# A change to a kernel

A Trainium2 kernel in raw Bass. Each change is traced through the code before it is run; then its result is given, and at the end why.

## The inputs

From the reference program:

~~~python
D_MODEL = 1024
BATCH = 1
SEQ = 1024
DEPTH = 1
RET_HEADS = 4
RET_DK = 128
RET_DV = 256
GLA_HEADS = 4
GLA_DK = 128
GLA_DV = 256
GLA_GATE_RANK = 16
GLA_GATE_NORMALIZER = 16.0
CHUNK = 128
N_BRANCHES = 2
N_EXPERTS = 16
EC_CAPACITY_FACTOR = 2
D_FF = 2816
ROPE_THETA = 10000.0
NORM_EPS = 1e-6
RET_QK = RET_HEADS * RET_DK
RET_V = RET_HEADS * RET_DV
GLA_QK = GLA_HEADS * GLA_DK
GLA_V = GLA_HEADS * GLA_DV
IN_SPLITS = (RET_QK, RET_QK, RET_V, RET_V,
             GLA_QK, GLA_QK, GLA_V, GLA_V, 2 * GLA_GATE_RANK,
             N_BRANCHES * D_MODEL)
D_IN = sum(IN_SPLITS)
kernel_name = 'hybrid_retention_gla_ec_moe_encoder'
_drawn_inputs = setup_inputs
def setup_inputs(seed: int = 0) -> dict:
    key = jax.random.key(seed)
    ks = jax.random.split(key, 24)
    L, D = DEPTH, D_MODEL
    f32 = jnp.float32
    def dense(k, shape, fan_in):
        return jax.random.normal(k, shape, f32) * fan_in ** -0.5
    def gain(k, shape):
        return 1.0 + 0.02 * jax.random.normal(k, shape, f32)
    gamma0 = 1.0 - 2.0 ** (-5.0 - np.arange(RET_HEADS))
    logit0 = jnp.asarray(np.log(gamma0) - np.log1p(-gamma0), f32)
    return {
        'x': jax.random.normal(ks[0], (BATCH, SEQ, D), f32),
        'positions': jnp.broadcast_to(jnp.arange(SEQ, dtype=jnp.int32), (BATCH, SEQ)),
        'norm_mix': gain(ks[1], (L, D)),
        'w_in': dense(ks[2], (L, D, D_IN), D),
        'ret_decay_fwd': logit0 + 0.05 * jax.random.normal(ks[3], (L, RET_HEADS), f32),
        'ret_decay_bwd': logit0 + 0.05 * jax.random.normal(ks[4], (L, RET_HEADS), f32),
        'ret_norm': gain(ks[5], (L, RET_V)),
        'gla_gate_w_fwd': dense(ks[6], (L, GLA_GATE_RANK, GLA_QK), GLA_GATE_RANK),
        'gla_gate_b_fwd': 0.1 * jax.random.normal(ks[7], (L, GLA_QK), f32),
        'gla_gate_w_bwd': dense(ks[8], (L, GLA_GATE_RANK, GLA_QK), GLA_GATE_RANK),
        'gla_gate_b_bwd': 0.1 * jax.random.normal(ks[9], (L, GLA_QK), f32),
        'gla_norm': gain(ks[10], (L, GLA_V)),
        'w_branch_ret': dense(ks[11], (L, RET_V, D), RET_V),
        'w_branch_gla': dense(ks[12], (L, GLA_V, D), GLA_V),
        'w_out': dense(ks[13], (L, D, D), D),
        'norm_ffn': gain(ks[14], (L, D)),
        'w_router': dense(ks[15], (L, D, N_EXPERTS), D),
        'w_gate': dense(ks[16], (L, N_EXPERTS, D, D_FF), D),
        'w_up': dense(ks[17], (L, N_EXPERTS, D, D_FF), D),
        'w_down': dense(ks[18], (L, N_EXPERTS, D_FF, D), D_FF),
        'norm_final': gain(ks[19], (D,)),
    }
def setup_inputs(seed=0):
    import zlib
    import numpy as np
    out = dict(_drawn_inputs(seed))
    spreads = {}
    factors = {'ret_norm': 5.868,
     'gla_gate_b_fwd': 4.179,
     'gla_gate_b_bwd': 4.279,
     'gla_norm': 6.069,
     'norm_ffn': 3.961,
     'norm_final': 2.833}
    for name, (base, spread) in spreads.items():
        noise = np.random.default_rng([zlib.crc32(name.encode()), seed]).standard_normal(out[name].shape)
        drawn = base * np.exp(spread * noise) if base else spread * noise
        out[name] = jnp.asarray(drawn.astype(out[name].dtype))
    for name, factor in factors.items():
        out[name] = (out[name] * factor).astype(out[name].dtype)
    return out
~~~

## The kernel

This version passes the check below. Parts that the changes do not touch are left out, as marked.

~~~python
import itertools
from contextlib import ExitStack
import numpy as np
import concourse.bass as bass
from concourse import mybir
ALU = mybir.AluOpType
ACT = mybir.ActivationFunctionType
F32 = mybir.dt.float32
F32R = mybir.dt.float32r
I32 = mybir.dt.int32
U32 = mybir.dt.uint32
AX_X = mybir.AxisListType.X
P = 128
SEQ = 1024
D = 1024
NT = SEQ // P
KC = D // P
HEADS = 4
DK = 128
# ... lines 20 to 25 left out
QK_SCALE = DK ** -0.5
# ... lines 27 to 31 left out
C_IDENT, C_AHEAD, C_BEHIND, C_ROW = 0, 128, 256, 384
C_UPTO, C_AFTER = 640, 768
C_INV_FREQ, C_COL, C_EPS, C_CHUNK, C_ONE = 896, 897, 899, 900, 901
N_CONST = 904
# ... lines 36 to 53 left out
class Chain:
# ... lines 55 to 58 left out
    def mark(self, ins):
        self.n += 1
        ins.then_inc(self.sem, 1)
# ... lines 62 to 72 left out
def product(nc, out, x, w, x_at, w_at, chunks=KC, start=True, stop=True):
    for kc in range(chunks):
        for xi, wi in ((0, 0), (0, 1), (1, 0)):
            last = nc.tensor.matmul(out, x_at(x[xi], kc), w_at(w[wi], kc),
                                    start=start and kc == 0 and (xi, wi) == (0, 0),
                                    stop=stop and kc == chunks - 1 and (xi, wi) == (1, 0))
    return last
def mixer(nc, sems, x_in, x, consts, norm_mix, w_in, decay, ret_norm, positions, gate_w, gate_b, gla_norm, w_branches,
          w_out, norm_ffn, w_router, cst, store, affinity, sums, x_mid, h_mid):
    HD, SLOTS, RAW = 2 * HEADS, 3, 2
# ... lines 83 to 88 stand in the diff
        return ((0, 0), (1, 0), (0, 1), (1, 1)) if hd == 0 else ((0, 0), (0, 1), (1, 0), (1, 1))
    def middle_of(hd):
        if hd + 1 < HD:
            fill = [("A", hd + 1, i) for i in range(4)]
        else:
            fill = [("R", 0, i) for i in range(4)]
        s = [("S", hd, i) for i in range(NT - 1)]
        z = [("Z", hd + 1, i) for i in range(4)]
        if hd == 0:
            return [fill[0], *s[0:2], fill[1], *s[2:4], fill[2], *s[4:7], fill[3]]
        if HEADS <= hd + 1 < HD:
            return [*s[0:2], fill[0], *s[2:4], fill[1], *s[4:6], z[0], fill[2], s[6], z[1], fill[3], *z[2:4]]
# ... lines 101 to 107 stand in the diff
            units += [("E", hd - 1, u) for u in range(16)]
            blocks += [("E", hd - 1, 0), ("B", hd, 0), ("B", hd, 1), ("E", hd - 1, 1)]
        else:
            blocks += [("B", hd, 0), ("B", hd, 1)]
        if hd + 1 < HD:
            units += [("A", hd + 1, i) for i in range(4)]
            blocks += [("A", hd + 1, 0), ("A", hd + 1, 1)]
        else:
            units += [("R", 0, u) for u in range(4)]
            blocks += [("R", 0, 0), ("R", 0, 1)]
        units += [("C", hd, i) for i in range(4)]
# ... lines 119 to 149 left out
    with ExitStack() as ctx:
        sb = lambda n, s, d=F32: ctx.enter_context(nc.sbuf_tensor(f"m_{n}", s, d))
        sem = lambda n: sems.enter_context(nc.semaphore(f"m_{n}"))
        psum = lambda n, s: ctx.enter_context(nc.psum_tensor(f"m_{n}", s, F32))
# ... lines 154 to 157 left out
        hT = [sb(f"hT{k}", [P, KC, SEQ], F32R) for k in range(2)]
        hT_at = nc.sbuf_base - 8 * KC * SEQ
        area = sb("area", [P, 20992])
        area_at = nc.sbuf_base - 4 * 20992
# ... lines 162 to 165 left out
        stage_at = nc.sbuf_base - 4 * 4 * HALF
# ... lines 167 to 169 left out
        gains = [sb(f"gain{b}", [P, KC]) for b in range(2)]
        mix_gain = sb("mix_gain", [P, KC])
        ffn_gain = sb("ffn_gain", [P, KC])
        router = sb("router", [P, KC, EXPERTS])
        stat = sb("stat", [P, 6, NT])
# ... lines 175 to 182 left out
        logit = sb("logit", [P, NT, EXPERTS])
        peak = sb("peak", [P, 3, NT])
        proj = [psum(f"proj{b}", [P, HALF]) for b in range(2)]
        work = [psum(f"work{b}", [P, HALF]) for b in range(2)]
        out = psum("out", [P, NT, DV])
# ... lines 188 to 195 stand in the diff
        tmp = at("tmp", area_at, 4096, [P, 2, SEQ])
        qd = at("qd", area_at, 6144, [P, 2, SEQ])
        kd = at("kd", area_at, 8192, [P, 2, SEQ])
        qw = at("qw", area_at, 10240, [P, 2, SEQ])
        kw = at("kw", area_at, 12288, [P, NT, 2, DK])
        o_n = at("o_n", area_at, 12288, [P, NT, DV])
        v_sb = at("v", area_at, 14336, [P, NT, DV])
        probs_ret = at("probs_ret", area_at, 4096, [P, NT, P])
        probs_gla = at("probs_gla", area_at, 6144, [P, NT, P])
        states = at("states", area_at, 17408, [P, 2, NT - 1, DV])
        oT = [at(f"oT{k}", area_at, 16384 + 2048 * k, [P, 2, SEQ], F32R) for k in range(2)]
        rows = at("rows", area_at, 7168, [P, HEADS, 2, P])
        dists = at("dists", area_at, 9216, [P, HEADS, P])
        x_sb = at("x", area_at, 12288, [P, NT, D])
# ... lines 210 to 220 left out
        ident = cst[:, C_IDENT:C_IDENT + P]
        const_in = sem("const_in")
        gain_in = sem("gain_in")
        ones_ready = sem("ones_ready")
# ... lines 225 to 233 left out
        x_normed = sem("x_normed")
        h_high = sem("h_high")
        proj_done = sem("proj_done")
        proj_taken = [sem(f"proj_taken{b}") for b in range(2)]
        work_done = sem("work_done")
# ... lines 239 to 257 left out
        r_in = [sem(f"r_in{j}") for j in range(KC)]
# ... lines 259 to 293 left out
        def proj_bank(u):
            return proj[nth_unit[u] % 2]
        def work_bank(u):
            if u[0] == "N":
                n = nth_work[u] % 6
                return work[n][:] if n < 2 else out[:, 2 * n - 4:2 * n - 2, :].rearrange("p a e -> p (a e)")
            return work[nth_work[u] % 2]
        def wait_proj(eng, u):
            eng.wait_ge(proj_done, nth_unit[u] + 1)
        def wait_work(eng, u):
            eng.wait_ge(work_done, nth_work[u] + 1)
        def wait_proj_taken(eng, u):
            eng.wait_ge(proj_taken[nth_unit[u] % 2], nth_unit[u] // 2 + 1)
        def wait_work_taken(eng, u):
            eng.wait_ge(work_taken[nth_work[u] % 2], nth_work[u] // 2 + 1)
        def proj_took(ins, u):
            ins.then_inc(proj_taken[nth_unit[u] % 2], 1)
        def work_took(ins, u):
            ins.then_inc(work_taken[nth_work[u] % 2], 1)
        def wait_slot_free(eng, n):
# ... lines 314 to 319 left out
            if kind == "A":
                last = max(k for k, (w, _) in enumerate(qk_order(hd)) if w == i)
                wait_proj(eng, ("A", hd, last))
# ... lines 323 to 326 left out
            elif kind == "L":
                wait_proj(eng, ("L", 0, 1))
# ... lines 329 to 352 left out
        def _(sp):
            w = w_in[0].rearrange("(c p) n -> p c n", p=P)
            def load(n):
                kind, hd, i = blocks[n]
                b, h = hd // HEADS, hd % HEADS
                if n >= RAW:
                    sp.wait_ge(w_split, n - RAW + 1)
# ... lines 360 to 365 left out
                elif kind == "O":
                    c = 1 if hd == 2 else 0
                    src = w_out[0][2 * P * i:2 * P * (i + 1), c * HALF:(c + 1) * HALF
                                   ].rearrange("(c p) n -> p c n", p=P)
                elif kind == "L":
                    src = w[:, :, GATE_A:GATE_A + RANKS]
                else:
                    if kind == "A":
                        c0 = ((RET_Q, GLA_Q)[b], (RET_K, GLA_K)[b])[i] + h * DK
                    elif kind == "C":
                        c0 = (RET_G, GLA_G)[b] + h * DV + i * P
                    else:
                        c0 = GATE_LOGITS + (D if kind == "G" else 0) + i * P
                    src = w[:, :, c0:c0 + P]
# ... lines 380 to 391 stand in the diff
            sp.dma_start(pos_i[:], positions.to_broadcast([P, SEQ])).then_inc(table_in, 16)
            for k in range(2):
                sp.dma_start(lg[:, k, :], decay[k].to_broadcast([P, HEADS])).then_inc(table_in, 16)
            for b, gain in enumerate((ret_norm, gla_norm)):
                sp.dma_start(gains[b][:], gain).then_inc(small_in, 16)
            sp.dma_start(router[:], w_router[0].rearrange("(c p) n -> p c n", p=P)).then_inc(small_in, 16)
            with nc.allow_non_contiguous_dma(reason="a column of gains"):
                sp.dma_start(ffn_gain[:], norm_ffn[0].rearrange("(c p) -> p c", p=P)).then_inc(small_in, 16)
            for n in range(2, len(blocks)):
                load(n)
            for t in range(NT):
                sp.wait_ge(mid_taken, NT + t + 1)
                sp.dma_start(x_mid[t * P:(t + 1) * P, :], x_t[:, t, :]).then_inc(x_stored, 16)
                sp.wait_ge(h_normed, t + 1)
                sp.dma_start(h_mid[t * P:(t + 1) * P, :], h2[:, t % 4]).then_inc(h_stored[t % 4], 16)
        @block.gpsimd
        def _(pool):
# ... lines 409 to 445 left out
            for u in range(16):
# ... lines 447 to 451 left out
                if u == 3:
                    pool.dma_start(gain_row[:], norm_ffn.to_broadcast([P, D])).then_inc(row_in, 16)
# ... lines 454 to 457 left out
        def _(act):
            chain = Chain(act, act_chain)
            split = itertools.count()
            def split_high():
                n = next(split)
                act.wait_ge(w_loaded[n % RAW], 16 * (n // RAW + 1))
                wait_slot_free(act, n)
                nc.scalar.activation(part_block(n, 0), raw_block(n), ACT.Copy).then_inc(w_high, 1)
            def square(t):
                act.wait_ge(x_in[t], 16)
                if t:
                    act.wait_ge(x_squared, t)
                nc.scalar.activation(junk[:], x_sb[:, t, :], ACT.Square, accum_out=stat[:, 0, t:t + 1]
                                     ).then_inc(x_squared, 1)
            def root(g):
# ... lines 473 to 485 stand in the diff
                at = slice(half * HALF, half * HALF + HALF)
                scale, h0 = 1.0 if w else QK_SCALE, DK // 2
                wait_proj(act, u)
                nc.scalar.activation(swapped_sb[0:h0, 2 * w + half, :], proj_bank(u)[h0:DK, :], ACT.Copy, scale=scale)
                nc.scalar.activation(swapped_sb[h0:DK, 2 * w + half, :], proj_bank(u)[0:h0, :], ACT.Copy, scale=scale
                                     ).then_inc(swapped, 1)
                proj_took(nc.scalar.activation((qd, kd)[w][:, 0, at], proj_bank(u)[:], ACT.Copy, scale=scale), u)
            def take_qk(hd, i):
                u = ("A", hd, i)
                w, half = qk_order(hd)[i]
                at = slice(half * HALF, half * HALF + HALF)
                scale = 1.0 if w else QK_SCALE
# ... lines 498 to 510 left out
            def take_rank(half):
                u = ("L", 0, half)
                wait_proj(act, u)
                nc.scalar.activation(low_stack[0:STACKED, half * HALF:(half + 1) * HALF], proj_bank(u)[0:STACKED, :],
                                     ACT.Copy).then_inc(low_high, 1)
# ... lines 516 to 534 left out
            def high_of_flip(hd, i):
# ... lines 536 to 538 left out
                nc.scalar.activation(oT[0][:, i // 2, at], lit_sb[:, n % 4], ACT.Copy).then_inc(o_high, 1)
            def take_keys(hd):
                for i in range(2):
# ... lines 542 to 544 left out
                    for k in range(2):
                        ins = nc.scalar.activation(kw[:, 4 * i:4 * i + 4, k, :], src, ACT.Copy,
                                                   scale=cols[:, hd, k:k + 1])
                    work_took(ins, u)
            def read_gate(hd, i):
# ... lines 550 to 553 left out
                ins = nc.scalar.activation(tmp[:, i // 2, (i % 2) * HALF:(i % 2) * HALF + HALF], work_bank(u)[:], ACT.Abs)
# ... lines 555 to 558 left out
                else:
                    ins.then_inc(z_read, 1)
            def exp_near(hd, k, of_keys):
# ... lines 562 to 566 left out
                else:
                    nc.scalar.activation(kd[:, k, :], tmp[:, k, :], ACT.Exp, scale=-1.0).then_inc(exp_done, 1)
# ... lines 569 to 573 left out
                    nc.scalar.activation(dec_gla[:, k, :],
                                         curve[:, k, :].rearrange("p (n i) -> p n i", i=P)[:, :, last], ACT.Exp)
                else:
                    nc.scalar.activation(tmp[:, k, :], tmp[:, k, :], ACT.Exp).then_inc(exp_done, 1)
            act.wait_ge(ones_ready, 1)
# ... lines 579 to 611 stand in the diff
            nc.scalar.activation(lt[:, 0], lt[:, 0], ACT.Ln, bias=1.0).then_inc(act_tables, 1)
            take_rank(0)
            take_first_qk(2)
            split_high()
            split_high()
            take_first_qk(3)
# ... lines 618 to 620 left out
            nc.scalar.activation(dec_ret[:], lt[:, 3], ACT.Exp, scale=float(P))
            for k in range(2):
                nc.scalar.activation(cols[:, :, k], lt[:, 3, k, :], ACT.Exp, scale=cst[:, C_COL + k:C_COL + k + 1])
            for h in range(HEADS):
                for k in range(2):
                    ins = nc.scalar.activation(rows[:, h, k, :], cst[:, C_ROW + k * P:C_ROW + (k + 1) * P], ACT.Exp,
                                               scale=lt[:, 3, k, h:h + 1])
            ins.then_inc(act_tables, 1)
# ... lines 629 to 695 left out
            def high_of_merged(i):
                act.wait_ge(gated, i + 1)
                at = slice((i % 2) * HALF, (i % 2) * HALF + HALF)
                nc.scalar.activation(mT[0][:, i // 2, at], gla_sum[:, i % 4], ACT.Copy).then_inc(m_high, 1)
# ... lines 700 to 706 left out
            def square_mid(t, c):
# ... lines 708 to 710 left out
                nc.scalar.activation(lit_sb[:, 0], x_t[:, t, c * HALF:(c + 1) * HALF], ACT.Square,
                                     accum_out=stat[:, c, t:t + 1]).then_inc(mid_squared, 1)
# ... lines 713 to 718 left out
            def root_mid(g):
                act.wait_ge(mid_meaned, g + 1)
                at = slice(*MID_GROUPS[g])
                nc.scalar.activation(stat[:, 2, at], stat[:, 3, at], ACT.Sqrt).then_inc(mid_rooted, 1)
# ... lines 723 to 734 left out
            def exp_of(part):
                act.wait_ge(shifted, part + 1)
                nc.scalar.activation(logit[:, SOFT[part], :], logit[:, SOFT[part], :], ACT.Exp).then_inc(exped, 1)
# ... lines 738 to 754 left out
            for b in range(2):
                u = ("T", 0, b)
                wait_work(act, u)
                nc.scalar.activation(affinity[32 * b:32 * b + EXPERTS, :], work_bank(u)[0:EXPERTS, :], ACT.Copy)
        @block.vector
        def _(dve):
            chain = Chain(dve, dve_chain)
            split = itertools.count()
            def split_low():
                n = next(split)
                dve.wait_ge(w_high, n + 1)
                nc.vector.tensor_tensor(part_block(n, 1), raw_block(n), part_block(n, 0), ALU.subtract
                                        ).then_inc(w_split, 1)
            def root_of_x(g):
                at = slice(*GROUPS[g])
                dve.wait_ge(x_squared, GROUPS[g][1])
                nc.vector.tensor_scalar(stat[:, 3, at], stat[:, 0, at], 1.0 / D, EPS, ALU.mult, ALU.add
# ... lines 772 to 787 stand in the diff
                for half in range(2):
                    wait_proj_taken(dve, ("A", 0, qk_order(0).index((w, half))))
                nc.vector.tensor_tensor(dst, dst, curve[:, 0, :], ALU.mult)
                chain.link(nc.vector.tensor_tensor(other, other, curve[:, 1, :], ALU.mult))
                nc.vector.tensor_tensor(dst, dst, other, ALU.add).then_inc(roped, 2)
            def rope(hd, i):
                u = ("A", hd, i)
                w, half = qk_order(hd)[i]
                at = slice(half * HALF, half * HALF + HALF)
                dst = (qd, kd)[w][:, 0, at]
                dve.wait_ge(swapped, 4 * hd + i + 1)
                proj_took(nc.vector.scalar_tensor_tensor(out=dst, in0=proj_bank(u)[:], scalar=1.0 if w else QK_SCALE,
# ... lines 800 to 819 left out
            def take_scores(hd, part):
# ... lines 821 to 830 left out
                for i in (2 * part, 2 * part + 1):
# ... lines 832 to 834 left out
                    for k, c in enumerate((C_UPTO, C_AFTER)):
                        mask = cst[:, c:c + P].bitcast(U32).unsqueeze(1).to_broadcast([P, 2, P])
                        ins = nc.vector.copy_predicated(probs_of(hd)[:, 2 * i:2 * i + 2, :], mask, src[:, :, k, :])
# ... lines 838 to 855 left out
            def sum_gate(k):
                one = cst[:, C_ONE:C_ONE + 1].to_broadcast([P, P])
                for n in range(NT):
                    to, of = curve[:, k, n * P:(n + 1) * P], tmp[:, k, n * P:(n + 1) * P]
                    if k:
                        to, of = to[:, ::-1], of[:, ::-1]
                    ins = nc.vector.tensor_tensor_scan(to, one, of, 0.0, ALU.mult, ALU.add)
                chain.mark(ins)
            def middle(k):
                chain.wait()
                mid = P // 2 if k == 0 else P // 2 - 1
                nc.vector.tensor_tensor(diff(k), cum(k), cum(k)[:, :, mid:mid + 1].to_broadcast([P, NT, P]),
                                        ALU.subtract).then_inc(diff_done, 1)
            def weigh_near(hd, k):
                dve.wait_ge(exp_done, 4 * (hd - HEADS) + k + 1)
                last = P - 1 if k == 0 else 0
                nc.vector.tensor_tensor(diff(k), cum(k)[:, :, last:last + 1].to_broadcast([P, NT, P]), cum(k),
                                        ALU.subtract).then_inc(diff_done, 1)
# ... lines 874 to 879 left out
            def weigh_rows(hd):
# ... lines 881 to 883 left out
                for k in range(2):
                    ins = nc.vector.tensor_tensor(qw[:, k, :].rearrange("p (n i) -> p n i", i=P),
                                                  qd[:, 0, :].rearrange("p (n i) -> p n i", i=P),
                                                  rows[:, hd:hd + 1, k, :].to_broadcast([P, NT, P]), ALU.mult)
                ins.then_inc(q_weighted, 1)
# ... lines 889 to 905 left out
            def head_norm(hd):
                dve.wait_ge(rooted, hd + 1)
                inverse_root(nc, chain, small[:, 2, :], small[:, 1, :], small[:, 0, :], small[:, 3, :])
                for n in range(NT):
                    if is_ret(hd):
                        ins = nc.vector.tensor_scalar(o_n[:, n, :], out[:, n, :], mv[:, n, 0:1], small[:, 2, n:n + 1],
                                                      ALU.subtract, ALU.mult)
                    else:
                        ins = nc.vector.tensor_scalar(o_n[:, n, :], out[:, n, :], small[:, 2, n:n + 1], None, ALU.mult)
                    if n % 2:
                        ins.then_inc(out_normed, 1)
# ... lines 917 to 949 left out
            def low_of_merged(i):
                at = (slice(None), i // 2, slice((i % 2) * HALF, (i % 2) * HALF + HALF))
                dve.wait_ge(m_high, i + 1)
                nc.vector.tensor_tensor(mT[1][at], gla_sum[:, i % 4], mT[0][at], ALU.subtract).then_inc(m_split, 1)
# ... lines 954 to 976 left out
            def decay_rates():
                chain.link(nc.vector.tensor_scalar(lt[:, 1], lg[:], 0.0, None, ALU.min))
                dve.wait_ge(act_tables, 1)
                chain.link(nc.vector.tensor_tensor(lt[:, 3], lt[:, 1], lt[:, 0], ALU.subtract))
                for h in range(HEADS):
                    chain.link(nc.vector.tensor_scalar(dists[:, h, :], cst[:, C_AHEAD:C_AHEAD + P], lt[:, 3, 0, h:h + 1],
                                                       None, ALU.mult))
                    ins = nc.vector.scalar_tensor_tensor(out=dists[:, h, :], in0=cst[:, C_BEHIND:C_BEHIND + P],
                                                         scalar=lt[:, 3, 1, h:h + 1], in1=dists[:, h, :],
                                                         op0=ALU.mult, op1=ALU.add)
                ins.then_inc(tables_done, 1)
            def low_of_rank(half):
                u = ("L", 0, half)
                dve.wait_ge(low_high, half + 1)
                at = (slice(RANKS, 2 * RANKS), slice(half * HALF, (half + 1) * HALF))
                proj_took(nc.vector.tensor_tensor(low_stack[at], proj_bank(u)[RANKS:2 * RANKS, :], low_stack[at],
# ... lines 993 to 1023 stand in the diff
            split_low()
            decay_rates()
            split_low()
            low_of_rank(1)
# ... lines 1028 to 1035 left out
            nc.vector.tensor_scalar(low_stack[STACKED:P, :], whole_rows[STACKED:P, :].to_broadcast([P - STACKED, SEQ]),
# ... lines 1037 to 1179 left out
            def share_of_sum(part):
                at, n = SOFT[part], SOFT[part].stop - SOFT[part].start
                dve.wait_ge(exped, part + 1)
# ... lines 1183 to 1207 left out
        def _(pe):
            def part(b):
                pe.wait_ge(w_split, nth_block[b] + 1)
                return w_part[slot_of[nth_block[b]]]
            def begin_proj(u):
                n = nth_unit[u]
                if n >= 2:
                    pe.wait_ge(proj_taken[n % 2], n // 2)
                return proj[n % 2]
            def begin_work(u):
                n, behind = nth_work[u], 6 if u[0] == "N" else 2
                if n >= behind:
                    pe.wait_ge(work_taken[n % 2], (n - behind) // 2 + 1)
# ... lines 1221 to 1278 stand in the diff
                product(nc, dst[0:STACKED, :], w, hT, lambda a, kc: a[:, kc * STACKED:(kc + 1) * STACKED],
                        lambda a, kc: a[:, kc, half * HALF:(half + 1) * HALF]).then_inc(proj_done, 1)
            def project_v(hd, t):
                lower, upper = part(("B", hd, 0)), part(("B", hd, 1))
                if hd and t % 2 == 0:
                    pe.wait_ge(out_normed, 4 * (hd - 1) + t // 2 + 1)
                for kb, w in enumerate((lower, upper)):
                    last = product(nc, out[:, t, :], hT, w, lambda a, kc: a[:, 4 * kb + kc, t * P:(t + 1) * P],
                                   lambda a, kc: a[:, kc * DV:(kc + 1) * DV], chunks=4, start=kb == 0, stop=kb == 1)
                last.then_inc(v_done, 1)
            def branch(hd, i):
                u, e, half, j = ("E", hd, i), i // 8, (i % 8) // 4, i % 4
                w, dst = part(("E", hd, e)), begin_proj(u)
                if i in (0, 4):
                    pe.wait_ge(lit_used, nth_lit["C", hd, 2 + half] + 1)
                product(nc, dst[:], w, oT, lambda a, kc: a[:, kc * HALF + j * P:kc * HALF + (j + 1) * P],
                        lambda a, kc: a[:, kc, half * HALF:(half + 1) * HALF], chunks=2).then_inc(proj_done, 1)
            def turn_keys(hd, i):
# ... lines 1297 to 1309 left out
                last.then_inc(work_done, 1)
            def score(hd, i):
# ... lines 1312 to 1324 left out
                last.then_inc(work_done, 1)
            def state(hd, i):
# ... lines 1327 to 1334 left out
                last.then_inc(work_done, 1)
# ... lines 1336 to 1351 left out
            def turn_gate(hd, i):
                k, half, h = i // 2, i % 2, hd - HEADS
                if hd == HEADS:
                    if i == 0:
                        pe.wait_ge(gates_split, 2)
                    wait_proj_taken(pe, ("L", 0, half))
                nc.tensor.matmul(begin_work(("Z", hd, i))[:], gate_stack[k][:, h * DK:(h + 1) * DK],
                                 low_stack[:, half * HALF:(half + 1) * HALF], start=True, stop=True).then_inc(work_done, 1)
            def flip(hd, i):
                e, half = i // 2, i % 2
                pe.wait_ge(out_normed, 4 * hd + 2 * half + 2)
                dst = begin_work(("F", hd, i))
                for n in range(4):
                    last = nc.tensor.transpose(dst[:, n * P:(n + 1) * P], o_n[:, 4 * half + n, e * P:(e + 1) * P], ident)
# ... lines 1366 to 1379 stand in the diff
                    for t in range(6):
                        branch(hd - 1, 2 * t)
                        branch(hd - 1, 2 * t + 1)
                        if t:
                            project_v(hd, t - 1)
# ... lines 1385 to 1456 left out
            def turn_mid(t, c):
# ... lines 1458 to 1460 left out
                for n in range(4):
                    kc = 4 * c + n
                    last = nc.tensor.transpose(dst[:, n * P:(n + 1) * P], x_t[:, t, kc * P:(kc + 1) * P], ident)
                last.then_inc(work_done, 1)
# ... lines 1465 to 1504 left out
            turn_shares(0, range(4)).then_inc(work_done, 1)
# ... lines 1506 to 1509 left out
            turn_shares(1, (6, 7)).then_inc(work_done, 1)
    return stored
def experts(nc, sems, mid_stored, affinity, store, cst, x_mid, h_mid, w_gate, w_up, w_down, norm_final, out):
    WIDE = (1024, 1024, 768)
    FIRST = (0, 1024, 2048)
    TILES = len(WIDE)
    BLOCKS = [w // P for w in WIDE]
    RAW, PARTS, AHEAD = 9, 4, 3
    SLOT = 2 * D
# ... lines 1519 to 1521 left out
        at, found = 0, []
# ... lines 1523 to 1527 left out
    for kind, i in (("gate", 0), ("up", 0), ("gate", 1), ("up", 1), ("down", 0), ("gate", 2), ("up", 2),
                    ("down", 1), ("down", 2)):
# ... lines 1530 to 1533 left out
    for k, (kind, i, _, _) in enumerate(order):
# ... lines 1535 to 1539 left out
    def size(k):
        kind, i, _, n = order[k]
# ... lines 1542 to 1544 left out
    with ExitStack() as ctx:
        sb = lambda n, s, d=F32: ctx.enter_context(nc.sbuf_tensor(f"e_{n}", s, d))
        sem = lambda n: sems.enter_context(nc.semaphore(f"e_{n}"))
        psum = lambda n, s: ctx.enter_context(nc.psum_tensor(f"e_{n}", s, F32))
        raw = [sb(f"raw{s}", [P, SLOT]) for s in range(RAW)]
        part = [[sb(f"part{s}{k}", [P, SLOT], F32R) for k in range(2)] for s in range(PARTS)]
# ... lines 1551 to 1568 left out
        stat = sb("stat", [P, 5, NT + 1])
# ... lines 1570 to 1574 left out
        gate_ps = psum("gate_ps", [P, 2, 512])
# ... lines 1576 to 1616 left out
        gain_in = sem("gain_in")
# ... lines 1618 to 1626 left out
        ident = cst[:, C_IDENT:C_IDENT + P]
# ... lines 1628 to 1637 left out
        def _(sp):
            def load(e, k):
# ... lines 1640 to 1649 left out
                sp.dma_start(dst, src).then_inc(raw_in[k % RAW], 16)
            for s, n in mid_stored:
                sp.wait_ge(s, n)
            for k in range(RAW):
                load(0, k)
            def body(e, last):
                for k in range(UNITS - RAW if last else UNITS):
                    sp.wait_ge(w_split, UNITS * e + k + 1)
                    load(e + (k + RAW) // UNITS, (k + RAW) % UNITS)
                if last:
                    for m in range(1, NT // 2):
                        sp.wait_ge(w_split, UNITS * LAST + UNITS - RAW + m)
# ... lines 1662 to 1664 left out
            sp.wait_ge(gathered, 16)
            loop(sp, body)
            for t in range(EARLY, NT):
                sp.wait_ge(normed, t + 1)
                sp.dma_start(out[0, t * P:(t + 1) * P, :], x_tile(t)).then_inc(out_stored, 16)
            sp.wait_ge(out_stored, 16 * (NT - EARLY))
        @block.gpsimd
        def _(pool):
# ... lines 1673 to 1687 left out
            def body(e, last):
                if last:
# ... lines 1690 to 1692 left out
                    pool.dma_start(gain_row[:], norm_final.unsqueeze(0).to_broadcast([P, D])).then_inc(gain_in, 16)
# ... lines 1694 to 1719 left out
        def _(act):
            act.sem_inc(y_taken, 1)
            act.sem_inc(silu_done, 1)
            def split_high(e, k):
                n = UNITS * e + k
                act.wait_ge(raw_in[k % RAW], 16 * (UNITS // RAW) * e + 16 * (k // RAW + 1))
                act.wait_ge(unit_done, n + 1)
                nc.scalar.activation(part[k % PARTS][0][:, 0:size(k)], raw[k % RAW][:, 0:size(k)], ACT.Copy
                                     ).then_inc(w_high, 1)
            def x_part(e, u):
                act.wait_ge(x_turned, 2 * e + u + 1)
                nc.scalar.activation(xgT[0][:, 4 * u:4 * u + 4, :], turn[u][:], ACT.Copy).then_inc(x_high, 1)
# ... lines 1732 to 1735 left out
            nc.scalar.activation(pair[SECOND:ROWS, 0, :], top[SECOND:ROWS, ::-1], ACT.Copy).then_inc(chosen, 1)
# ... lines 1737 to 1747 left out
            def root(g):
                first, end = END_GROUPS[g]
                act.wait_ge(meaned, g + 1)
                nc.scalar.activation(stat[:, 1, first:end], stat[:, 3, first:end], ACT.Sqrt).then_inc(rooted, 1)
            def body(e, last):
                for p in range(UNITS):
                    for i in range(TILES):
                        if p == ends["gate", i] + 1:
                            act.wait_ge(unit_done, PARTS + UNITS * e + p)
                            act.wait_ge(act_done, TILES * e + i + 1)
                            nc.scalar.activation(columns(silu, i), bank(gate_ps, i), ACT.Silu).then_inc(silu_done, 1)
                        if p == ends["up", i] + 4:
                            for g in range(GROUPS):
                                n = group_blocks(i, g)
                                act.wait_ge(act_turned, GROUPS * (TILES * e + i) + g + 1)
                                nc.scalar.activation(actT[i % 2][0][:, 4 * g:4 * g + n, :], turn[g][:, 0:n, :],
                                                     ACT.Copy).then_inc(act_high, 1)
# ... lines 1765 to 1792 left out
                nc.scalar.activation(y_sb[:].rearrange("p (h n) -> p h n", h=2), y_ps[:], ACT.Copy,
                                     scale=weight_now[:, 0:1]).then_inc(y_taken, 1)
            loop(act, body)
        @block.vector
        def _(dve):
            chain = Chain(dve, dve_chain)
            dve.sem_inc(act_done, 1)
            def split_low(e, k):
                dve.wait_ge(w_high, UNITS * e + k + 1)
                nc.vector.tensor_tensor(part[k % PARTS][1][:, 0:size(k)], raw[k % RAW][:, 0:size(k)],
                                        part[k % PARTS][0][:, 0:size(k)], ALU.subtract).then_inc(w_split, 1)
            def x_part(e, u):
                dve.wait_ge(x_high, 2 * e + u + 1)
                nc.vector.tensor_tensor(xgT[1][:, 4 * u:4 * u + 4, :], turn[u][:], xgT[0][:, 4 * u:4 * u + 4, :],
                                        ALU.subtract).then_inc(x_split, 1)
# ... lines 1808 to 1846 left out
            def norm_row(t):
                if t == 0:
                    dve.wait_ge(gain_in, 16)
# ... lines 1850 to 1911 left out
        def _(pe):
# ... lines 1913 to 1915 left out
            for of in range(2):
                last = nc.tensor.transpose(turn[0][:, of, 0:ROWS], pair[:, of, :], ident[0:ROWS, 0:ROWS])
            last.then_inc(lists_turned, 1)
            def turn_x(e):
                pe.wait_ge(gathered, 16 * e + 16)
                for u in range(2):
                    for c in range(4):
# ... lines 1923 to 1928 stand in the diff
                pe.wait_ge(act_done, 1 + TILES * e + i + 1)
                if i == 0:
                    pe.wait_ge(x_split, 2 * e + 2)
                else:
                    pe.wait_ge(act_split, GROUPS * (TILES * e + i))
                for g in range(GROUPS):
                    for c in range(group_blocks(i, g)):
                        b = 4 * g + c
                        last = nc.tensor.transpose(turn[g][:, c, :], act_sb[:, b * P:(b + 1) * P], ident)
                    last.then_inc(act_turned, 1)
            def body(e, last):
                for k, (kind, i, c0, n) in enumerate(order):
# ... lines 1941 to 1947 left out
                    if kind == "down":
# ... lines 1949 to 1952 left out
                        for j in range(n):
                            c = c0 + j
                            for xi, wi in ((0, 0), (0, 1), (1, 0)):
                                for half in range(2):
                                    ins = nc.tensor.matmul(
# ... lines 1958 to 1961 left out
                    else:
# ... lines 1963 to 1977 left out
                        for m, (kc, j, xi, wi) in enumerate(turns):
                            if first_x and xi and not turns[m - 1][2]:
                                pe.wait_ge(x_split, 2 * e + 1)
                            for half in range(2):
                                ins = nc.tensor.matmul(
# ... lines 1983 to 1985 left out
                    ins.then_inc(unit_done, 1)
            loop(pe, body)
def build_encoder(nc, x, positions, consts, norm_mix, w_in, decay_fwd, decay_bwd, ret_norm, gate_w_fwd, gate_b_fwd,
# ... lines 1989 to 1993 left out
    with ExitStack() as sems, nc.sbuf_tensor("cst", [P, N_CONST], F32) as cst, \
            nc.sbuf_tensor("store", [P, SEQ], F32) as store:
        x_in = [sems.enter_context(nc.semaphore(f"x_in{t}")) for t in range(NT)]
        affinity = store[0:32 + EXPERTS, 0:SEQ // 2]
        stored = mixer(nc, sems, x_in, x, consts, norm_mix, w_in, (decay_fwd, decay_bwd), ret_norm, positions,
                       (gate_w_fwd, gate_w_bwd), (gate_b_fwd, gate_b_bwd), gla_norm, (w_branch_ret, w_branch_gla),
                       w_out, norm_ffn, w_router, cst, store, affinity, sums, x_mid, h_mid)
        experts(nc, sems, stored, affinity, store, cst, x_mid, h_mid, w_gate, w_up, w_down, norm_final, out)
# ... lines 2002 to 2020 left out
~~~

## The check

Each version is built for the chip and then run in the instruction-level simulator with its race detector on. The run must end, and the outputs must be finite and agree with the reference within bounds. A version can fail by a data race, a semaphore race, a deadlock, NaN or inf, wrong values, a read of memory that it has not written, or a refusal by the build. The simulator fills memory that was never written with NaN and refuses most reads of bytes that still belong to an earlier tile.

## Change 1, to the kernel above

~~~diff
--- before.py
+++ after.py
@@ -83,6 +83,7 @@
     GROUPS = ((0, 1), (1, 2), (2, 4), (4, 6), (6, NT))
     MID_GROUPS = ((0, 2), (2, 4), (4, 6), (6, 7), (7, 8))
     HALF = SEQ // 2
+    TURNED, PAIR = 4, 2 * P
     def is_ret(hd):
         return hd < HEADS
     def qk_order(hd):
@@ -101,7 +102,7 @@
         return [*s[0:2], fill[0], *s[2:4], fill[1], *s[4:6], fill[2], s[6], fill[3]]
     blocks = [("A", 0, 0), ("A", 0, 1), ("L", 0, 0)]
     FIRST = [("A", 0, 0), ("A", 0, 1), ("L", 0, 0), ("A", 0, 2), ("A", 0, 3), ("L", 0, 1)]
-    units = [("M", 0, 0), ("M", 0, 1)] + FIRST
+    units = list(FIRST)
     works = [("N", 0, u) for u in range(2 * NT)]
     for hd in range(HD):
         if hd:
@@ -188,8 +189,8 @@
         def at(n, base, first, shape, d=F32):
             return nc.alloc_sbuf_tensor_at(f"m_{n}", shape, d, offset=base + 4 * first)
         w_part.append([at(f"w_part{SLOTS}{k}", stage_at, 1024 * k, [P, 1024], F32R) for k in range(2)])
-        mix_row = at("mix_row", stage_at, 0, [P, D])
-        ones = at("ones", area_at, 5120, [P, 1])
+        diag = at("diag", stage_at, 0, [P, TURNED, P])
+        ones = at("ones", area_at, 5120, [P, P])
         qk_raw = at("qk_raw", area_at, 0, [P, 2, SEQ])
         swapped_sb = at("swapped", area_at, 0, [P, 4, HALF])
         curve = at("curve", area_at, 2048, [P, 2, SEQ])
@@ -380,12 +381,12 @@
                 dst = w_raw[n % RAW][:, 0:block_width(n)].rearrange("p (c n) -> p c n", c=src.shape[1])
                 with nc.allow_non_contiguous_dma(reason="128-byte rows of the gate's low rank"):
                     sp.dma_start(dst, src).then_inc(w_loaded[n % RAW], 16)
-            with nc.allow_non_contiguous_dma(reason="a column of gains"):
-                sp.dma_start(mix_gain[:], norm_mix).then_inc(gain_in, 16)
-            sp.dma_start(cst[:, 0:P], consts[:, 0:P]).then_inc(gain_in, 16)
             for t in range(NT):
                 sp.dma_start(x_sb[:, t, :], x[0, t * P:(t + 1) * P, :]).then_inc(x_in[t], 16)
-                if t == 3:
+                if t == 1:
+                    sp.dma_start(cst[:, 0:P], consts[:, 0:P]).then_inc(gain_in, 16)
+                    with nc.allow_non_contiguous_dma(reason="a column of gains"):
+                        sp.dma_start(mix_gain[:], norm_mix).then_inc(gain_in, 16)
                     load(0)
                     load(1)
             sp.dma_start(cst[:, P:N_CONST], consts[:, P:N_CONST]).then_inc(const_in, 16)
@@ -473,13 +474,13 @@
                 act.wait_ge(x_meaned, g + 1)
                 at = slice(*GROUPS[g])
                 nc.scalar.activation(stat[:, 1, at], stat[:, 3, at], ACT.Sqrt).then_inc(x_rooted, 1)
-            def h_high_of(t):
-                for half in range(2):
-                    u = ("N", 0, 2 * t + half)
+            def h_high_of(m):
+                for kc in range(KC):
+                    u = ("N", 0, 4 * m + kc // 2)
                     wait_work(act, u)
-                    nc.scalar.activation(hT[0][:, 4 * half:4 * half + 4, t * P:(t + 1) * P],
-                                         work_bank(u)[:].rearrange("p (c n) -> p c n", n=P), ACT.Copy
-                                         ).then_inc(h_high, 1)
+                    at = (kc % 2) * PAIR
+                    nc.scalar.activation(hT[0][:, kc, m * PAIR:(m + 1) * PAIR], work_bank(u)[:, at:at + PAIR], ACT.Copy,
+                                         scale=mix_gain[:, kc:kc + 1]).then_inc(h_high, 1)
             def take_first_qk(i):
                 u = ("A", 0, i)
                 w, half = qk_order(0)[i]
@@ -579,33 +580,27 @@
             nc.scalar.activation(small[:, 0, 0:1], ones[:, 0:1], ACT.Sqrt)
             square(0)
             root(0)
-            for u in (("M", 0, 0), ("M", 0, 1)):
-                wait_proj(act, u)
-                proj_took(nc.scalar.activation(mix_row[:, u[2] * HALF:(u[2] + 1) * HALF], proj_bank(u)[:], ACT.Copy), u)
             square(1)
+            split_high()
             root(1)
+            split_high()
+            act.wait_ge(gain_in, 32)
+            h_high_of(0)
             square(2)
-            h_high_of(0)
             square(3)
             root(2)
             h_high_of(1)
-            split_high()
-            split_high()
-            h_high_of(2)
-            h_high_of(3)
             square(4)
             square(5)
             root(3)
             split_high()
+            take_first_qk(0)
             square(6)
             square(7)
-            h_high_of(4)
             root(4)
-            h_high_of(5)
-            take_first_qk(0)
-            h_high_of(6)
-            h_high_of(7)
             take_first_qk(1)
+            h_high_of(2)
+            h_high_of(3)
             act.wait_ge(table_in, 48)
             chain.link(nc.scalar.activation(lt[:, 0], lg[:], ACT.Abs))
             chain.link(nc.scalar.activation(lt[:, 0], lt[:, 0], ACT.Exp, scale=-1.0))
@@ -772,16 +767,22 @@
                                         ).then_inc(x_meaned, 1)
                 dve.wait_ge(x_rooted, g + 1)
                 inverse_root(nc, chain, stat[:, 2, at], stat[:, 1, at], stat[:, 3, at], stat[:, 4, at])
-            def norm_x(t):
-                nc.vector.scalar_tensor_tensor(out=x_sb[:, t, :], in0=x_sb[:, t, :], scalar=stat[:, 2, t:t + 1],
-                                               in1=mix_row[:], op0=ALU.mult, op1=ALU.mult).then_inc(x_normed, 1)
-            def h_low_of(t):
-                for half in range(2):
-                    u = ("N", 0, 2 * t + half)
-                    dve.wait_ge(h_high, 2 * t + half + 1)
-                    at = (slice(None), slice(4 * half, 4 * half + 4), slice(t * P, (t + 1) * P))
-                    work_took(nc.vector.tensor_tensor(hT[1][at], work_bank(u)[:].rearrange("p (c n) -> p c n", n=P),
-                                                      hT[0][at], ALU.subtract), u)
+            def scale_x(t):
+                if t < TURNED:
+                    to, of = diag[:, t, :], ident
+                else:
+                    to = of = x_sb[:, t, :]
+                nc.vector.tensor_scalar(to, of, stat[:, 2, t:t + 1], None, ALU.mult).then_inc(x_normed, 1)
+            def h_low_of(m):
+                for kc in range(KC):
+                    u = ("N", 0, 4 * m + kc // 2)
+                    dve.wait_ge(h_high, 8 * m + kc + 1)
+                    at, of = (slice(None), kc, slice(m * PAIR, (m + 1) * PAIR)), (kc % 2) * PAIR
+                    ins = nc.vector.scalar_tensor_tensor(out=hT[1][at], in0=work_bank(u)[:, of:of + PAIR],
+                                                         scalar=mix_gain[:, kc:kc + 1], in1=hT[0][at],
+                                                         op0=ALU.mult, op1=ALU.subtract)
+                    if kc % 2:
+                        work_took(ins, u)
             def rope_first(w):
                 dst = (qd, kd)[w][:, 0, :]
                 other = swapped_sb[:, 2 * w:2 * w + 2, :].rearrange("p a n -> p (a n)")
@@ -993,31 +994,26 @@
                                                   ALU.subtract), u)
             nc.vector.memset(ones[:], 1.0).then_inc(ones_ready, 1)
             root_of_x(0)
-            for u in (("M", 0, 0), ("M", 0, 1)):
-                wait_proj_taken(dve, u)
-            norm_x(0)
+            dve.wait_ge(gain_in, 32)
+            scale_x(0)
             root_of_x(1)
-            norm_x(1)
+            scale_x(1)
+            split_low()
             h_low_of(0)
+            split_low()
             root_of_x(2)
-            norm_x(2)
-            norm_x(3)
+            scale_x(2)
+            scale_x(3)
+            h_low_of(1)
+            root_of_x(3)
+            scale_x(4)
+            scale_x(5)
             split_low()
-            h_low_of(1)
+            root_of_x(4)
+            scale_x(6)
+            scale_x(7)
             h_low_of(2)
             h_low_of(3)
-            root_of_x(3)
-            norm_x(4)
-            norm_x(5)
-            split_low()
-            split_low()
-            h_low_of(4)
-            root_of_x(4)
-            norm_x(6)
-            h_low_of(5)
-            norm_x(7)
-            h_low_of(6)
-            h_low_of(7)
             whole_turns()
             low_of_rank(0)
             take_turns(first, second)
@@ -1221,58 +1217,37 @@
                 return work_bank(u)
             def turn_x(t):
                 pe.wait_ge(x_normed, t + 1)
-                for half in range(2):
-                    dst = begin_work(("N", 0, 2 * t + half))
-                    for c in range(4):
-                        kc = 4 * half + c
-                        last = nc.tensor.transpose(dst[:, c * P:(c + 1) * P], x_sb[:, t, kc * P:(kc + 1) * P], ident)
-                    last.then_inc(work_done, 1)
-            def project(u, b, half, meanwhile=()):
+                for kc in range(KC):
+                    u = ("N", 0, 4 * (t // 2) + kc // 2)
+                    dst = begin_work(u) if t % 2 == 0 and kc % 2 == 0 else work_bank(u)
+                    at = (kc % 2) * PAIR + (t % 2) * P
+                    x_of = x_sb[:, t, kc * P:(kc + 1) * P]
+                    if t < TURNED:
+                        last = nc.tensor.matmul(dst[:, at:at + P], x_of, diag[:, t, :], start=True, stop=True)
+                    else:
+                        last = nc.tensor.transpose(dst[:, at:at + P], x_of, ident)
+                    if t % 2 and kc % 2:
+                        last.then_inc(work_done, 1)
+            def project(u, b, half):
                 w, dst = part(b), begin_proj(u)
-                if not meanwhile:
-                    product(nc, dst[:], w, hT, lambda a, kc: a[:, kc * P:(kc + 1) * P],
-                            lambda a, kc: a[:, kc, half * HALF:(half + 1) * HALF]).then_inc(proj_done, 1)
-                    return
-                for i, t in enumerate(meanwhile):
-                    last = product(nc, dst[:], w, hT, lambda a, kc: a[:, (4 * i + kc) * P:(4 * i + kc + 1) * P],
-                                   lambda a, kc: a[:, 4 * i + kc, half * HALF:(half + 1) * HALF], chunks=4,
-                                   start=i == 0, stop=i == 1)
-                    if i == 1:
-                        last.then_inc(proj_done, 1)
-                    turn_x(t)
-            def project_first():
-                w, dst = part(("A", 0, 0)), begin_proj(("A", 0, 0))
-                pe.wait_ge(h_high, 8)
+                product(nc, dst[:], w, hT, lambda a, kc: a[:, kc * P:(kc + 1) * P],
+                        lambda a, kc: a[:, kc, half * HALF:(half + 1) * HALF]).then_inc(proj_done, 1)
+            def project_pair(i, m):
+                u, at = ("A", 0, i), (m % 2) * PAIR
+                w = part(("A", 0, qk_order(0)[i][0]))
+                dst = proj_bank(u) if m % 2 else begin_proj(u)
                 for kc in range(KC):
-                    for wi in range(2):
-                        nc.tensor.matmul(dst[:], w[wi][:, kc * P:(kc + 1) * P], hT[0][:, kc, 0:HALF],
-                                         start=(kc, wi) == (0, 0), stop=False)
-                turn_x(4)
-                for t in range(6, 8):
-                    wait_work_taken(pe, ("N", 0, t))
-                for kc in range(KC):
-                    last = nc.tensor.matmul(dst[:], w[0][:, kc * P:(kc + 1) * P], hT[1][:, kc, 0:HALF], start=False,
-                                            stop=kc == KC - 1)
-                last.then_inc(proj_done, 1)
-                turn_x(5)
-            def spread_gain():
-                pe.wait_ge(gain_in, 32)
-                for half in range(2):
-                    dst = begin_proj(("M", 0, half))
-                    for c in range(4):
-                        kc = 4 * half + c
-                        last = nc.tensor.matmul(dst[:, c * P:(c + 1) * P], mix_gain[:, kc:kc + 1].to_broadcast([P, P]),
-                                                ident, start=True, stop=True)
+                    if kc % 2 == 0:
+                        wait_work_taken(pe, ("N", 0, 4 * m + kc // 2))
+                    for wi, hi in ((0, 0), (0, 1), (1, 0)):
+                        last = nc.tensor.matmul(dst[:, at:at + PAIR], w[wi][:, kc * P:(kc + 1) * P],
+                                                hT[hi][:, kc, m * PAIR:(m + 1) * PAIR],
+                                                start=(kc, wi, hi) == (0, 0, 0), stop=(kc, wi, hi) == (KC - 1, 1, 0))
+                if m % 2:
                     last.then_inc(proj_done, 1)
             def project_qk(hd, i):
                 w, half = qk_order(hd)[i]
-                if (hd, i) == (0, 0):
-                    project_first()
-                    return
-                if hd == 0:
-                    wait_work_taken(pe, ("N", 0, 8 * half + 6))
-                    wait_work_taken(pe, ("N", 0, 8 * half + 7))
-                project(("A", hd, i), ("A", hd, w), half, (6, 7) if (hd, i) == (0, 1) else ())
+                project(("A", hd, i), ("A", hd, w), half)
             def project_low(half):
                 u = ("L", 0, half)
                 w, dst = part(("L", 0, 0)), begin_proj(u)
@@ -1366,14 +1341,26 @@
                 last.then_inc(work_done, 1)
             def project_lit(u):
                 project(u, (u[0], u[1], u[2] // 2), u[2] % 2)
-            spread_gain()
-            for t in range(4):
-                turn_x(t)
-            for kind, _, i in FIRST:
-                if kind == "L":
-                    project_low(i)
-                else:
-                    project_qk(0, i)
+            def idle_products(count, of):
+                for _ in range(count):
+                    nc.tensor.matmul(proj[0][:, 0:P], of[:], of[:], start=True, stop=True)
+            pe.wait_ge(ones_ready, 1)
+            idle_products(18, ones)
+            pe.wait_ge(gain_in, 32)
+            for m in range(2):
+                turn_x(2 * m)
+                turn_x(2 * m + 1)
+                for i in range(2):
+                    project_pair(i, m)
+            turn_x(4)
+            turn_x(5)
+            project_low(0)
+            turn_x(6)
+            turn_x(7)
+            for m in range(2, 4):
+                project_pair(2, m)
+            project_qk(0, 3)
+            project_low(1)
             for hd in range(HD):
                 nxt = hd + 1
                 if hd:
@@ -1923,6 +1910,8 @@
                         kc = 4 * u + c
                         last = nc.tensor.transpose(turn[u][:, c, :], xg[:, kc * P:(kc + 1) * P], ident)
                     last.then_inc(x_turned, 1)
+            for _ in range(16):
+                nc.tensor.matmul(gate_ps[:, 0, 0:P], ident, ident, start=True, stop=True)
             pe.wait_ge(lists_taken, 2)
             turn_x(0)
             def turn_act(e, i):
~~~

### Trace

1. The diff, hunk by hunk.
- Constants: `TURNED, PAIR = 4, 2 * P`, so PAIR = 256.
- `units = list(FIRST)`: the two "M" units go and every `nth_unit` falls by 2.
- `diag` [P, 4, 128] replaces `mix_row` at `stage_at`; `ones` grows from [P, 1] to [P, P] at area word 5120.
- SP: both `gain_in` DMAs, `load(0)` and `load(1)` move to t == 1.
- ACT `h_high_of(m)`: 8 copies of 256 columns, scaled by `mix_gain`, 8 `h_high` increments per m.
- ACT order: splits earlier, new `gain_in` wait, `take_first_qk(0)` and `(1)` before `h_high_of(2)`.
- DVE `scale_x`, `h_low_of(m)`: `diag`, `x_sb`, `hT[1]`, `x_normed`, `work_taken`.
- DVE order rewritten; M waits gone.
- PE `turn_x` fills the N banks in tile pairs; `project_pair` is new; `project_first`, `spread_gain` and the hd == 0 waits go.
- PE order: 18 idle matmuls into `proj[0]`, then pairs.
- Experts: 16 idle matmuls into `gate_ps[:, 0, 0:P]`.

2. Unit numbers. `qk_order(0)` = (0,0), (1,0), (0,1), (1,1). A00 is 0 (`proj[0]`), A01 is 1 (`proj[1]`), L0 is 2 (`proj[0]`), A02 is 3 (`proj[1]`), A03 is 4 (`proj[0]`), L1 is 5 (`proj[1]`). PE increments `proj_done` in the order A00, A01 (both at m = 1), L0, A02 (m = 3), A03, L1, which matches the numbering.

3. N banks. Unit n = 4m + kc//2 and `nth_work % 6`: n = 0, 1 are `work[0]`, `work[1]`; n = 2..5 are `out[:, 0:2]` to `out[:, 6:8]`, each 2 × 256 fp32 = one 2 KiB bank. m = 0 uses units 0..3, m = 1 units 4..7 (6, 7 reuse the work banks), m = 2 units 8..11, m = 3 units 12..15. `begin_work` for n ≥ 6 waits `work_taken[n % 2] >= (n - 6)//2 + 1`: n = 6 waits for unit 0, n = 15 for unit 9. The odd tile increments `work_done` at odd kc, once per unit in order: 16 in all, as before. `work_took` fires at odd kc, also 16.

4. Do ACT and DVE now meet inside one unit's bank? `h_high_of(0)`, kc = 0: `wait_work` needs `work_done >= 1`, reads `work[0][:, 0:256]`, increments `h_high` to 1. kc = 1: u is again ("N", 0, 0), the wait `work_done >= 1` is already met, and ACT reads `work[0][:, 256:512]`. `h_low_of(0)`, kc = 0: `dve.wait_ge(h_high, 8 * m + kc + 1)` is `h_high >= 1`, then `in0=work_bank(u)[:, of:of + PAIR]` reads `work[0][:, 0:256]`. Only ACT's kc = 0 copy lies behind that wait.

5. Does anything else put ACT's kc = 1 read before or after DVE's kc = 0 read? On DVE the lines before `h_low_of(0)` are `scale_x(1)` and `split_low()`, whose wait `w_high >= 1` comes from an ACT copy issued before `h_high_of(0)`. On ACT the kc = 1 copy waits on nothing from DVE. Both reads cover all 128 partitions of the same 2 KiB bank; DVE's is released by the end of ACT's kc = 0 copy, and ACT's kc = 1 copy simply follows that copy in ACT's order. The Trainium skill, "PSUM — Partial Sum Buffer", states that two engines on one bank and quadrant at once raise a collision, a ScalarE read against a VectorE read included, even at disjoint columns, and that the guard must be by bank. The old code had one ACT read of the whole bank per unit and `h_high >= 2 * t + half + 1` after it, so DVE entered only once ACT had left. The new code has an unordered pair in every unit: m = 1, kc = 0 (`h_high >= 9`, bank `out[:, 4:6]`), through m = 3, kc = 6 (`h_high >= 31`, unit 15, `out[:, 2:4]`). This is a bank conflict that nothing orders.

6. PE writes against those reads. Both tiles of a pair write a unit before `work_done` reaches n + 1: tile 1's kc = 1 matmul is the last write into `work[0]`, and that page gives matmuls completion in program order. Reuse waits on `work_taken`, set by DVE's odd-kc read, which follows `h_high` for both halves. The PE side is closed by `begin_work`.

7. `start=True` in shared banks. Each `turn_x` matmul is single and overwrites its 128 columns; cleared bits leave data. In `project_pair` the m = 0 group ends before the m = 1 group starts in columns 256:512, and the interleaved i = 1 group is in the other bank. No partial sum is lost. The idle products start groups of their own in `proj[0]` ahead of A00 on the same engine, behind `ones_ready`.

8. Values. `matmul(dst, x_of, diag[:, t, :])` gives x[p, m] × rstd[p] transposed, features on partitions, so `mix_gain[:, kc]` is the right per-partition scale. All operands are fp32 in SBUF; the `scalar_tensor_tensor` has one PSUM input. `ident` and `mix_gain` are read after `gain_in >= 32` on DVE, ACT and PE, and both DMAs make up the 32. `x_in[t]` reaches PE through `x_squared`, then `x_normed`.

9. Aliases. `diag` shares `stage_at` with the extra `w_part` slot, and `ones` (words 5120..5247) lies inside `tmp`, `probs_ret`. Which block first takes that slot, and who first writes `tmp`, is in lines left out.

10. A cycle? PE `project_pair(0, 0)` needs `w_split >= 1` and `work_taken`; DVE gives both after ACT's first split and `h_high_of(0)`, which needs only `turn_x(1)`. `project_pair(1, 0)` needs `w_split >= 2`, DVE's second `split_low`, unblocked. `project_low(0)` needs `w_split >= 3` and `proj_taken[0] >= 1`; ACT gives the third split and `take_first_qk(0)` after `root(3)`, needing A00 only. `turn_x(4)` needs units 2..5 taken, `turn_x(6)` units 6..9, the last two from `h_low_of(2)`, after ACT's `h_high_of(2)`, which needs `turn_x(5)`, earlier on PE. The chain resolves.

11. Removed waits. The hd == 0 waits on units 14, 15 are replaced by `project_pair(2, 3)`, which waits units 12..15 before `project_qk(0, 3)`; `project_low(0)` follows the waits on units 4..7. Split counts on ACT and DVE stay three in this stretch. The experts' idle matmuls write `gate_ps` ahead of PE's own later groups, with `ident` long loaded; ordering against the mixer's last PSUM reads is in lines left out.

12. Weighing. No cycle or count mismatch appears in the printed lines. The pair in step 5 lacks an ordering on every schedule and arises first at `h_low_of(0)`, kc = 0 against `h_high_of(0)`, kc = 1 in `work[0]`, ahead of the open aliases of step 9. The forecast is a PSUM bank conflict reported as a data race; the residual chance of a pass rests on the detector not treating two reads as a conflict.

Verdict before the run: it fails with a data race (chance of passing: 17 in 100).

### Result

The version failed with a data race.

~~~text
PsumBankConflict: PSUM bank conflict (core 0): DVE READ(m_work0) and the earlier Activation READ(m_work0) both use PSUM bank 2, partitions 0-31, and nothing orders them: the earlier instruction is Activation instruction #9 and engine DVE is only synchronized with Activation instructions through #8.
Prior Instruction I-764 : ACT Activation wait:S[m_work_done]>=1 out=[dt.float32r@m_hT0_set+1024:[[8192, 128], [1, 256]]] in=[dt.float32@m_work0_set+256:[[512, 128], [1, 256]], 0, dt.float32@m_mix_gain_set+1:[[8, 128], [1, 1]], 0] func=ActivationFunctionType.Copy  update:S[m_h_high]++1
Current Instruction I-2315 : DVE TensorScalarPtr wait:S[m_h_high]>=1 out=[dt.float32r@m_hT1_set:[[8192, 128], [1, 256]]] in=[dt.float32@m_work0_set:[[512, 128], [1, 256]], dt.float32@m_mix_gain_set:[[8, 128], [1, 1]], dt.float32r@m_hT0_set:[[8192, 128], [1, 256]]] op0=AluOpType.mult reverse0=False op1=AluOpType.subtract reverse1=False apply_transpose=False is_tensor_scalar_addr=False is_scalar_tensor_tensor=True is_tensor_tensor_scan=False negate_second_output=False 
~~~

## Trying a fix

Step 5 found it: I-764, Activation #9, is the kc = 1 copy of `work[0]`; I-2315 is DVE's kc = 0 read, and `h_high>=1` covers only #8. DVE must wait for both copies of each bank; its single wait line serves every unit.

~~~diff
--- before.py
+++ after.py
@@ -777,5 +777,5 @@
                 for kc in range(KC):
                     u = ("N", 0, 4 * m + kc // 2)
-                    dve.wait_ge(h_high, 8 * m + kc + 1)
+                    dve.wait_ge(h_high, 8 * m + kc // 2 * 2 + 2)
                     at, of = (slice(None), kc, slice(m * PAIR, (m + 1) * PAIR)), (kc % 2) * PAIR
                     ins = nc.vector.scalar_tensor_tensor(out=hT[1][at], in0=work_bank(u)[:, of:of + PAIR],
~~~

The wait becomes 8m + 2, 4, 6, 8 for the four units, so ACT has left a bank before DVE enters; `begin_work` guards its reuse. The largest count, 32, equals ACT's total, and ACT's second copy needs nothing from DVE, so no cycle arises. The risk left is a fault hidden by the first: the larger `ones`, the left-out place of `junk` now that `take_first_qk(0)` precedes `square(6)`, or the idle products. A pass is likelier than not. Chance of passing: 80 in 100.

The patched version passed the check.

The pass confirms that the wait cures the bank conflict and that the forecast's other risks brought no failure in the simulator; the patched version was not run on a chip. It adds no more order than the bank needs and gives up only the overlap of VectorE's even-`kc` read with ScalarE's odd-`kc` copy of that bank. The printed code shows no second place to mend.

## Why change 1 failed

The rule that decides it is in the Trainium skill, "PSUM — Partial Sum Buffer": two engines on one bank and quadrant at the same time collide, read against read and disjoint columns included. Before the change, one ScalarE copy read the whole bank and `h_high >= 2 * t + half + 1` followed it. A run on a chip could go wrong too: that page reports status 1004 and wrong data for colliding readers when the accesses overlap.

The trace in hindsight. Steps 4 and 5 decided it and named the reported pair. The recount holds: `h_high >= 9` on unit 4, `out[:, 4:6]`; `h_high >= 31` on unit 15, `out[:, 2:4]`. One aside in step 9 is false and does not touch the verdict: `ones`, words 5120..5247 of `area`, lies inside `tmp` (4096..6143) but not inside `probs_ret`, which is [P, NT, P] and ends at word 5119. Step 9 (aliases of `diag` and `ones`) and the end of step 11 (`gate_ps` idle matmuls) rested on left-out lines. The patched version keeps those lines and passes, so the simulator finds no race there, and no deadlock, as step 10 held. The doubt in step 12 is settled: the detector counts two reads as a conflict when two engines make them in one PSUM bank and quadrant and nothing orders them.

To carry over. When a change splits one engine's access to a PSUM bank into several instructions, check that each of them is ordered against every access by another engine to the same bank and quadrant, reads included. A wait that covers only the instruction whose columns are needed is not enough.
